# A change to a kernel

A Trainium2 kernel in Tile. Each change is traced through the code before it is run; then its result is given, and at the end why.

## The inputs

From the reference program:

~~~python
D_MODEL = 1024
BATCH = 1
SEQ = 256
DEPTH = 2
GRID_W = 64
CTX_LEN = 256
N_MIXERS = 2
RET_HEADS = 4
RET_QK_DIM = D_MODEL // RET_HEADS
RET_V_DIM = 2 * D_MODEL // RET_HEADS
RET_CHUNK = 128
NAT_HEAD_DIM = 32
NAT_HEADS = D_MODEL // NAT_HEAD_DIM
NAT_WIN_ROWS = 8
NAT_WIN_COLS = 16
MLP_HIDDEN = 4 * D_MODEL
ROPE_BASE = 10000.0
LN_EPS = 1e-5
DN_ALPHA = (2.0 * DEPTH) ** 0.25
DN_BETA = (8.0 * DEPTH) ** -0.25
N_RET_LAYERS = (DEPTH + 1) // 2
N_NAT_LAYERS = DEPTH // 2
kernel_name = 'hybrid_retention_natten_dit'
_drawn_inputs = setup_inputs
def setup_inputs(seed: int = 0) -> dict:
    key = jax.random.key(seed)
    ks = jax.random.split(key, 17)
    f32 = jnp.float32
    def nrm(k, shape, scale):
        return jax.random.normal(k, shape, f32) * scale
    qk_w = RET_HEADS * RET_QK_DIM
    v_w = RET_HEADS * RET_V_DIM
    base_decay = jnp.log(-jnp.log(1.0 - 2.0 ** (-5.0 - jnp.arange(RET_HEADS, dtype=f32))))
    return {
        'x': nrm(ks[0], (BATCH, SEQ, D_MODEL), 1.0),
        'c': nrm(ks[1], (BATCH, D_MODEL), 1.0),
        'ctx': nrm(ks[2], (BATCH, CTX_LEN, D_MODEL), 1.0),
        'c_ctx': nrm(ks[3], (D_MODEL,), 1.0),
        'ada_w': nrm(ks[4], (DEPTH, D_MODEL, 6 * D_MODEL), 0.5 * D_MODEL ** -0.5),
        'ada_b': nrm(ks[5], (DEPTH, 6 * D_MODEL), 0.02),
        'ret_w_in': nrm(ks[6], (N_RET_LAYERS, D_MODEL, 2 * qk_w + 2 * v_w), D_MODEL ** -0.5),
        'ret_w_o': nrm(ks[7], (N_RET_LAYERS, v_w, D_MODEL), DN_BETA * v_w ** -0.5),
        'ret_decay': base_decay + nrm(ks[8], (N_RET_LAYERS, 2, RET_HEADS), 0.1),
        'nat_w_in': nrm(ks[9], (N_NAT_LAYERS, D_MODEL, 3 * D_MODEL), D_MODEL ** -0.5),
        'nat_w_o': nrm(ks[10], (N_NAT_LAYERS, D_MODEL, D_MODEL), DN_BETA * D_MODEL ** -0.5),
        'nat_rpb': nrm(ks[11], (N_NAT_LAYERS, NAT_HEADS, 2 * NAT_WIN_ROWS - 1, 2 * NAT_WIN_COLS - 1), 0.1),
        'mlp_w1': nrm(ks[12], (DEPTH, D_MODEL, MLP_HIDDEN), D_MODEL ** -0.5),
        'mlp_w2': nrm(ks[13], (DEPTH, MLP_HIDDEN, D_MODEL), DN_BETA * MLP_HIDDEN ** -0.5),
        'ln_g': 1.0 + nrm(ks[14], (DEPTH, 2, D_MODEL), 0.02),
        'ln_b': nrm(ks[15], (DEPTH, 2, D_MODEL), 0.02),
    }
def setup_inputs(seed=0):
    import zlib
    import numpy as np
    out = dict(_drawn_inputs(seed))
    spreads = {}
    factors = {'ada_b': 3.274, 'nat_rpb': 64.0}
    for name, (base, spread) in spreads.items():
        noise = np.random.default_rng([zlib.crc32(name.encode()), seed]).standard_normal(out[name].shape)
        drawn = base * np.exp(spread * noise) if base else spread * noise
        out[name] = jnp.asarray(drawn.astype(out[name].dtype))
    for name, factor in factors.items():
        out[name] = (out[name] * factor).astype(out[name].dtype)
    return out
~~~

## The kernel

This version passes the check below. Parts that the changes do not touch are left out, as marked.

~~~python
import math
from contextlib import ExitStack
import numpy as np
import concourse.bass as bass
import concourse.tile as tile
from concourse import mybir
from concourse._compat import with_exitstack
F32 = mybir.dt.float32
F32R = mybir.dt.float32r
AF = mybir.ActivationFunctionType
ALU = mybir.AluOpType
PSUM = bass.MemoryType.PSUM
DRAM = bass.MemoryType.DRAM
P = 128
D = 1024
KC = D // P
NT = 512
NLAT = 256
GRID_W = 64
RH = 4
DK = 256
DV = 512
NH = 32
HD = 32
HID = 4096
EPS = 1e-5
ALPHA = (2.0 * 2) ** 0.25
BIG = 1.0e30
CONST_COLS = {}
def make_consts():
    f = np.float32
    parts = []
    def add(name, a):
        off = sum(p.shape[1] for p in parts)
        CONST_COLS[name] = (off, a.shape[1])
        parts.append(a.astype(f))
# ... lines 37 to 46 left out
    inside = (kc[None, :] >= cs[:, None]) & (kc[None, :] < cs[:, None] + 16)
    add("wmask", np.where(inside, 0.0, BIG))
    inv = f(1.0) / (f(10000.0) ** (np.arange(0, 128, 2, dtype=f) / f(128.0)))
    row = np.arange(NLAT // GRID_W).astype(f)
    col = np.arange(GRID_W).astype(f)
    inv2 = inv[p % 64]
    for nm, ax in (("row", row), ("col", col)):
        ang = (ax[None, :] * inv2[:, None]).astype(f)
        add("cos" + nm, np.cos(ang))
        sg = np.where(p < 64, 1.0, -1.0)[:, None]
        add("sin" + nm, np.sin(ang) * sg)
    base = np.concatenate(parts, axis=1)
    d = (np.arange(384)[None, :] - 128 - p[:, None]).astype(f)
    return np.ascontiguousarray(base, dtype=f), np.ascontiguousarray(d)
CONSTS, DIST = make_consts()
class InOrder:
    def __init__(self, tc, engine, on):
        self.tc, self.engine, self.on = tc, engine, on
    def __getattr__(self, name):
        f = getattr(self.engine, name)
        def call(*args, **kwargs):
            r = f(*args, **kwargs)
            return self.tc.keep_in_program_order(r) if self.on else r
        return call
PIN = {"sync"}
# ... lines 72 to 94 left out
):
    nc = tc.nc
    pe, act, dve, pool, sp = (
        InOrder(tc, getattr(nc, e), e in PIN)
        for e in ("tensor", "scalar", "vector", "gpsimd", "sync")
    )
    ec = ctx.enter_context
    WB = 5
    cpool = ec(tc.tile_pool(name="cpool", bufs=1))
    rawp = ec(tc.tile_pool(name="rawp", bufs=4))
    hip = ec(tc.tile_pool(name="hip", bufs=WB))
    lop = ec(tc.tile_pool(name="lop", bufs=WB))
    smp = ec(tc.tile_pool(name="smp", bufs=4))
    scp = ec(tc.tile_pool(name="scp", bufs=8))
    arena = ec(tc.tile_pool(name="arena", bufs=1))
    dram = ec(tc.tile_pool(name="dram", bufs=1, space=DRAM))
    psp = ec(tc.tile_pool(name="psp", bufs=8, space=PSUM))
    uid = [0]
    def nm(s):
        uid[0] += 1
        return f"{s}_{uid[0]}"
    def bank(s="ps"):
        return psp.tile([P, 512], F32, tag="ps", name=nm(s))
    def slot(i, shape, dt, s):
        return arena.tile(shape, dt, tag=f"s{i}", name=nm(s))
    def scr(s, dt=F32):
        return scp.tile([P, 512], dt, tag="scr", name=nm(s))
    def tsl(t):
        return slice(t * P, (t + 1) * P)
    def split(raw_ap, hi_ap, lo_ap, eng=None):
        act.copy(out=hi_ap, in_=raw_ap)
        (eng or dve).tensor_sub(out=lo_ap, in0=raw_ap, in1=hi_ap.bitcast(F32))
    def mm3(o, a, b, start, stop):
        (ah, al), (bh, bl) = a, b
        pe.matmul(o, lhsT=ah, rhs=bh, start=start, stop=False)
        pe.matmul(o, lhsT=ah, rhs=bl, start=False, stop=False)
        pe.matmul(o, lhsT=al, rhs=bh, start=False, stop=stop)
    specs = []
    def w_rows(wt, r0, nr, c0, ncol):
        specs.append((wt[r0 : r0 + nr, c0 : c0 + ncol], nr // P, ncol))
    WI, WO = ret_w_in[0], ret_w_o[0]
# ... lines 136 to 152 left out
    def spec_w1(l, f0):
        for u in range(2):
            w_rows(mlp_w1[l], 512 * u, 512, f0, 256)
    for hf in range(2):
        for fp in range(8):
            spec_w1(0, hf * 2048 + fp * 256)
        for half in range(2):
            for u in range(8):
                w_rows(mlp_w2[0], hf * 2048 + u * 256, 256, half * 512, 512)
    NW, NWO = nat_w_in[0], nat_w_o[0]
    def spec_nq(base, gp):
        for u in range(2):
            w_rows(NW, 512 * u, 512, base + gp * 256, 256)
    def spec_nv(half):
        for u in range(4):
            w_rows(NW, 256 * u, 256, 2 * D + half * 512, 512)
    for kind, i in (
        ("q", 0), ("q", 1), ("q", 2), ("k", 0), ("v", 0), ("k", 1), ("k", 2), ("v", 1), ("q", 3), ("k", 3)
    ):
        if kind == "v":
            spec_nv(i)
        else:
            spec_nq(D if kind == "k" else 0, i)
    for u in range(4):
        for half in range(2):
# ... lines 178 to 185 left out
    def take(n, ahead=WB):
        first = taken[0]
        while len(units) < min(first + max(n, ahead), len(specs)):
            src, k, ncol = specs[len(units)]
            raw = rawp.tile([P, k, ncol], F32, tag="raw", name=nm("raw"))
            sp.dma_start(out=raw[:], in_=src.rearrange("(k p) n -> p k n", p=P))
            hi = hip.tile([P, k, ncol], F32R, tag="hi", name=nm("hi"))
            lo = lop.tile([P, k, ncol], F32R, tag="lo", name=nm("lo"))
            split(raw[:], hi[:], lo[:])
            units.append((hi, lo))
        taken[0] = first + n
        return units[first : first + n]
    cst = cpool.tile([P, CONSTS.shape[1]], F32, tag="cst", name="cst")
    crow = cpool.tile([96, P], F32, tag="crow", name="crow")
    sp.dma_start(out=crow[0:8, :], in_=c.rearrange("a (k p) -> (a k) p", p=P))
    act.dma_start(out=crow[8:16, :], in_=c_ctx.rearrange("(k p) -> k p", p=P))
    sp.dma_start(out=cst[:], in_=consts)
    act.dma_start(out=crow[16:48, :], in_=ln_g.rearrange("l i (k p) -> (l i k) p", p=P))
    act.dma_start(out=crow[48:80, :], in_=ln_b.rearrange("l i (k p) -> (l i k) p", p=P))
    def cv(name, p0=0, p1=P):
        o, w = CONST_COLS[name]
        return cst[p0:p1, o : o + w]
    ident = cv("ident")
    lnT = cpool.tile([P, 2, 2, 2, KC], F32, tag="lnT", name="lnT")
    cT = cpool.tile([P, KC, 16, 2], F32, tag="cT", name="cT")
    scol = cpool.tile([P, 2, KC], F32, tag="scol", name="scol")
    pc = bank("pc")
    pe.transpose(pc[:, 0:80], crow[0:80, :], ident[0:80, 0:80])
    act.activation(out=scol[:].rearrange("p a k -> p (a k)"), in_=pc[:, 0:16], func=AF.Silu)
    for t in range(2):
        dve.tensor_copy(
            out=cT[:, :, :, t], in_=scol[:, t, :].unsqueeze(2).broadcast_to([P, KC, 16])
        )
    dve.tensor_copy(out=lnT[:].rearrange("p a b c k -> p (a b c k)"), in_=pc[:, 16:80])
    lns = dram.tile([64, P], F32, tag="lns", name="lns")
    lsc = scr("lsc")
    pool.tensor_scalar_mul(out=lsc[0:80, :P], in0=crow[0:80, :], scalar1=ALPHA)
    act.dma_start(out=lns[:], in_=lsc[16:80, :P])
    mhalf = cpool.tile([P, 1], F32, tag="mhalf", name="mhalf")
    dve.memset(mhalf[:], -0.5)
    RR = [cpool.tile([P, 2, D], F32, tag=f"R{t}", name=f"R{t}") for t in range(2)]
    R = [RR[t // 2][:, t % 2, :] for t in range(4)]
    NRPB = NH * 15 * 31
    rpb_copies = dram.tile([64, NRPB], F32, tag="rpbc", name="rpb_copies")
    rpb_base = rpb_copies[:]
    mods = {}
    grow = {}
    for l in range(2):
        for w in range(2):
            mods[l, w] = cpool.tile([P, 2, KC, 2], F32, tag=f"mod{l}{w}", name=f"mod{l}{w}")
            grow[l, w] = dram.tile([2, D], F32, tag=f"grow{l}{w}", name=f"grow{l}{w}")
    def ada_load(l, k, offs):
        raw = rawp.tile([P, 2, 512], F32, tag="raw", name=nm("rawa"))
        w_ap = ada_w[l]
        sp.dma_start(
            out=raw[:],
            in_=bass.AP(
                w_ap.tensor,
                w_ap.offset + k * P * 6 * D + offs[0],
                [[6 * D, P], [offs[1] - offs[0], 2], [1, 512]],
            ),
        )
        return raw
    def ada_quarter_load(i, ss):
        raws = []
        for kh in range(2):
            raw = slot(ss[kh], [P, 2, 4, 256], F32, "rawq")
            for s in range(2):
                w_ap = ada_w[0][512 * kh : 512 * kh + 512, s * D + 256 * i : s * D + 256 * i + 256]
                sp.dma_start(out=raw[:, s], in_=w_ap.rearrange("(k p) n -> p k n", p=P))
            raws.append(raw)
        return raws
    def ada_bias(l, offs, nb):
        brow = smp.tile([P, 256], F32, tag="brow", name=nm("brow"), bufs=1)
        ab = ada_b[l]
        for i in range(2):
            sp.dma_start(
                out=brow[64 * i : 64 * i + 64, :nb],
                in_=bass.AP(ab.tensor, ab.offset + offs[i], [[nb, 2], [0, 32], [1, nb]]),
            )
        return brow
    def ada_mm(pr, k, nb, rhs):
        lhsT = cT[:, k, :, :].rearrange("p a t -> p (a t)")
        for j in range(4):
            pe.matmul(
                pr[32 * j : 32 * j + 32, 0:nb],
                lhsT=lhsT,
                rhs=rhs(j),
                start=(k == 0),
                stop=(k == KC - 1),
                tile_position=(0, 32 * j),
            )
    def ada_columns(l, w, pr, brow, nb, c0):
        ni = nb // P
        row = smp.tile([P, 256], F32, tag="row", name=nm("row"), bufs=1)
        dve.tensor_add(out=row[:, :nb], in0=pr[:, 0:nb], in1=brow[:, :nb])
        for i in range(ni):
            pe.matmul(
                pr[:, 256 + 8 * i : 264 + 8 * i],
                lhsT=row[:, i * P : (i + 1) * P],
                rhs=cv("sel"),
                start=True,
                stop=True,
            )
        m = mods[l, w]
        for s in range(2):
            src = pr[:, 256 : 256 + 8 * ni].rearrange("p (i s j t) -> p s j i t", i=ni, s=2, j=2)[:, s]
            dst = m[:, s, c0 : c0 + 2 * ni, :].rearrange("p (j i) t -> p j i t", i=ni)
            dve.tensor_scalar_add(out=dst, in0=src, scalar1=float(s))
    def bg_stream():
        plan = []
        for l, w, part in (
            [(0, 0, 2), (0, 1, 0), (0, 1, 1), (0, 1, 2)]
            + [(1, 0, 0), (1, 0, 1), (1, 0, 2), (1, 1, 0), (1, 1, 1), (1, 1, 2)]
        ):
            sh, sc, g = 3 * w * D, (3 * w + 1) * D, (3 * w + 2) * D
            offs = (sh + 512 * part, sc + 512 * part) if part < 2 else (g, g + 512)
            for k in range(KC):
                plan.append((l, w, part, offs, k))
        nxt = ada_load(plan[0][0], plan[0][4], plan[0][3])
        yield
        for n, (l, w, part, offs, k) in enumerate(plan):
            raw = nxt
            if n + 1 < len(plan):
                nl, _, _, noffs, nk = plan[n + 1]
                nxt = ada_load(nl, nk, noffs)
            if k == 0:
                brow = ada_bias(l, offs, 256)
                pr = bank("pada")
            ada_mm(pr, k, 256, lambda j: raw[:, j // 2, (j % 2) * 256 : (j % 2 + 1) * 256])
            if k == KC - 1:
                if part < 2:
                    ada_columns(l, w, pr, brow, 256, 4 * part)
                else:
                    row = smp.tile([P, 256], F32, tag="row", name=nm("row"), bufs=1)
                    dve.tensor_add(out=row[:], in0=pr[:, 0:256], in1=brow[:])
                    for j in range(4):
                        act.dma_start(
                            out=grow[l, w][:, 256 * j : 256 * j + 256], in_=row[32 * j : 32 * j + 2, :]
                        )
            yield
    bgs = bg_stream()
    bg_done = [0]
    def bg(n=1):
        for _ in range(n):
            bg_done[0] += 1
            next(bgs, None)
    def bg_until(n):
        while bg_done[0] < n:
            bg()
    def load_gate(l, w, nt=2):
        G = cpool.tile([P, 2, D], F32, tag="G", name=nm("G"))
        gt = grow[l, w]
        for t in range(nt):
            act.dma_start(out=G[:, t, :], in_=gt[t : t + 1, :].broadcast_to([P, D]))
        return G
    hTh = cpool.tile([P, KC, NT], F32R, tag="hTh", name="hTh")
    hTl = cpool.tile([P, KC, NT], F32R, tag="hTl", name="hTl")
    def hs(k, a, b):
        return hTh[:, k, a:b], hTl[:, k, a:b]
    def modulate(src, t, A, B, quick=False):
        pts = []
        for half in range(2):
            pt = bank("pt")
            for i in range(4):
                pe.transpose(pt[:, tsl(i)], src[:, tsl(4 * half + i)], ident)
            pts.append(pt)
        for half in range(2):
            pt = pts[half]
            tmp = scr("aff")
            for i in range(4):
                k = 4 * half + i
                a, b = A[:, k, t // 2 : t // 2 + 1], B[:, k, t // 2 : t // 2 + 1]
                if i % 2 == 0:
                    dve.tensor_scalar(
                        out=tmp[:, tsl(i)], in0=pt[:, tsl(i)], scalar1=a, scalar2=b, op0=ALU.mult, op1=ALU.add
                    )
                else:
                    act.activation(
                        out=tmp[:, tsl(i)], in_=pt[:, tsl(i)], func=AF.Identity, scale=a, bias=b
                    )
            ks = slice(4 * half, 4 * half + 4)
            split(
                tmp[:].rearrange("p (k t) -> p k t", k=4), hTh[:, ks, tsl(t)], hTl[:, ks, tsl(t)],
                pool if t % 2 == 0 and not quick else dve,
            )
    def fold(l_ln, i_ln, l, w):
        AB = smp.tile([P, 2, KC, 2], F32, tag="AB", name=nm("AB"), bufs=1)
        m = mods[l, w]
        g = lnT[:, 0, l_ln, i_ln, :].unsqueeze(2).broadcast_to([P, KC, 2])
        b = lnT[:, 1, l_ln, i_ln, :].unsqueeze(2).broadcast_to([P, KC, 2])
        pool.tensor_mul(out=AB[:, 0], in0=m[:, 1], in1=g)
        pool.tensor_mul(out=AB[:, 1], in0=m[:, 1], in1=b)
        pool.tensor_add(out=AB[:, 1], in0=AB[:, 1], in1=m[:, 0])
        return AB[:, 0], AB[:, 1]
    def ln_tiles(gb, l, i, scaled=True):
        for a in range(2):
            if scaled:
                r = ((a * 2 + l) * 2 + i) * KC
                src = lns[r : r + KC, :].rearrange("(o k) p -> o (k p)", o=1)
            else:
                src = (ln_g, ln_b)[a][l, i : i + 1, :]
            sp.dma_start(out=gb[:, a, :], in_=src.broadcast_to([P, D]))
    def rstd_of(mv):
        r = smp.tile([P, 1], F32, tag="rstd", name=nm("rstd"))
        pool.tensor_scalar_add(out=r[:], in0=mv[:, 1:2], scalar1=EPS)
        pool.tensor_tensor(out=r[:], in0=r[:], in1=mhalf[:], op=ALU.pow)
        return r
    stats = {}
    def stat(t, half):
        if half == 0:
            stats[t] = smp.tile([P, 2, 6], F32, tag="st", name=nm("st"))
        dve.bn_stats(out=stats[t][:, half, :], in_=R[t][:, half * 512 : (half + 1) * 512])
    def normalize(t, xn, quick=False):
        mv = smp.tile([P, 2], F32, tag="mv", name=nm("mv"))
        dve.bn_aggr(out=mv[:], in_=stats[t][:])
        r = rstd_of(mv)
        if quick:
            for half in range(2):
                sl = slice(half * 512, (half + 1) * 512)
                dve.tensor_scalar(
                    out=xn[:, sl], in0=R[t][:, sl], scalar1=mv[:, 0:1], scalar2=r[:],
                    op0=ALU.subtract, op1=ALU.mult,
                )
            return
        nmr = smp.tile([P, 1], F32, tag="nmr", name=nm("nmr"))
        dve.tensor_scalar(
            out=nmr[:], in0=mv[:, 0:1], scalar1=r[:], scalar2=-1.0, op0=ALU.mult, op1=ALU.mult
        )
        act.activation(out=xn, in_=R[t], func=AF.Identity, scale=r[:], bias=nmr[:])
    def residual(t, xn, gb):
        pool.on = True
        pool.tensor_mul(out=R[t], in0=xn, in1=gb[:, 0, :])
        pool.tensor_add(out=R[t], in0=R[t], in1=gb[:, 1, :])
        pool.on = False
    def accumulate(ps, t, half, G, fast=False):
        sl = slice(half * 512, (half + 1) * 512)
        tmp = scr("acc")
        dve.tensor_mul(out=tmp[:], in0=ps[:], in1=G[:, t // 2, sl])
        eng = dve if fast else pool
        eng.tensor_add(out=R[t][:, sl], in0=R[t][:, sl], in1=tmp[:])
    S_TH, S_TL, S_VH, S_VL, S_GS, S_SH, S_SL, S_T0, S_T1 = range(9)
    pq = [bank("pq") for _ in range(2)]
    pv = [bank("pv") for _ in range(4)]
    AQ = ((S_GS, S_SH), (S_SL, S_VH))
    def quarter_loads(i):
        raws = ada_quarter_load(i, AQ[i % 2])
        for a, src in enumerate((x, ctx_in)):
            cols = slice(256 * i, 256 * i + 256)
            sp.dma_start(out=RR[a][:, :, cols], in_=src[0][:, cols].rearrange("(t p) c -> p t c", p=P))
        return raws
    def quarter_ada(pr, raws, kh):
        for k in range(4 * kh, 4 * kh + 4):
            ada_mm(pr, k, P, lambda j: raws[kh][:, j // 2, k - 4 * kh, (j % 2) * P : (j % 2 + 1) * P])
    strips = [slot(S_T0 + i, [P, 2, 2, 384], F32, "strips") for i in range(2)]
    def strip(h):
        return strips[h // 2][:, h % 2]
    def strip_tables():
        lgn = cpool.tile([P, 2, 8], F32, tag="lgn", name="lgn")
# ... lines 445 to 447 left out
        act.activation(out=lgn[:, 0], in_=lgn[:, 0], func=AF.Exp)
        pool.tensor_scalar_mul(out=lgn[:, 0], in0=lgn[:, 0], scalar1=-1.0)
        pool.tensor_scalar_mul(out=lgn[:, 1], in0=lgn[:, 0], scalar1=256.0)
        lgm = cpool.tile([P, 4], F32, tag="lgm", name="lgm")
        pool.tensor_scalar_mul(out=lgm[:], in0=lgn[:, 0, 4:8], scalar1=-1.0)
        dt = slot(S_VL, [P, 5, 384], F32, "dt")
        sp.dma_start(out=dt[:, 0], in_=dist)
        pool.tensor_scalar_max(out=dt[:, 1], in0=dt[:, 0], scalar1=0.0)
        for i, op in ((2, ALU.min), (3, ALU.is_ge), (4, ALU.is_le)):
            pool.tensor_scalar(
                out=dt[:, i], in0=dt[:, 0], scalar1=0.0, scalar2=-1.0 if i == 2 else 1.0 / 16.0,
                op0=op, op1=ALU.mult,
            )
        return lgn, lgm, dt
# ... lines 462 to 477 left out
    for j in range(4):
# ... lines 479 to 485 left out
        )
    pr = bank("pada")
    for kh in range(2):
        quarter_ada(pr, raws, kh)
    for i in range(4):
        ada_columns(0, 0, pr, brows[:, i], P, 2 * i)
        wq = take(1, 2)[0]
        wv = take(1, 1 if i < 3 else WB)[0]
        if i < 3:
            raws = quarter_loads(i + 1)
# ... lines 496 to 498 left out
        for k in (2 * i, 2 * i + 1):
            pt = bank("pt")
            for t in range(4):
                pe.transpose(pt[:, tsl(t)], R[t][:, tsl(k)], ident)
            tmp = scr("aff")
            dve.tensor_scalar(
                out=tmp[:, :NLAT], in0=pt[:, :NLAT], scalar1=m[:, 1, k, 0:1], scalar2=m[:, 0, k, 0:1],
                op0=ALU.mult, op1=ALU.add,
            )
            act.activation(
# ... lines 509 to 511 left out
        for kk in range(2):
            k = 2 * i + kk
            wh, wl = wq
            for dc in range(2):
                mm3(pq[dc][:], (wh[:, kk, tsl(dc)], wl[:, kk, tsl(dc)]), hs(k, 0, NT), k == 0, k == KC - 1)
            wh, wl = wv
            for t in range(4):
                mm3(pv[t][:], hs(k, t * P, (t + 1) * P), (wh[:, kk, :], wl[:, kk, :]), k == 0, k == KC - 1)
        act.on = dve.on = True
        for h in ((), (0,), (1,), (2, 3))[i]:
            make_strip(h, *tabs)
        act.on = dve.on = False
# ... lines 524 to 529 left out
    pe.on = sp.on = False
    cosr = cv("cosrow").unsqueeze(2).broadcast_to([P, 4, 64])
    cosc = cv("coscol").unsqueeze(1).broadcast_to([P, 4, 64])
    def sin_ap(dc, p0, p1):
        if dc == 0:
            return cv("sinrow", p0, p1).unsqueeze(2).broadcast_to([64, 4, 64])
        return cv("sincol", p0, p1).unsqueeze(1).broadcast_to([64, 4, 64])
# ... lines 537 to 550 left out
    def proj_T(th, tl):
        pb = [bank("pq") for _ in range(2)]
        for u in range(2):
            ((wh, wl),) = take(1)
            for dc in range(2):
                for kk in range(4):
                    k = 4 * u + kk
                    mm3(pb[dc][:], (wh[:, kk, tsl(dc)], wl[:, kk, tsl(dc)]), hs(k, 0, NT), k == 0, k == KC - 1)
            bg()
        rotate(pb, th, tl)
    def evac_v(pv, vh, vl):
        for t in range(4):
            act.copy(out=vh[:, t, :], in_=pv[t][:])
            dve.tensor_sub(out=vl[:, t, :], in0=pv[t][:], in1=vh[:, t, :].bitcast(F32))
    G1 = None
    for h in range(RH):
# ... lines 567 to 575 left out
        else:
# ... lines 577 to 580 left out
            vh = slot(S_VH, [P, 4, DV], F32R, "vh")
            vl = slot(S_VL, [P, 4, DV], F32R, "vl")
            pv = [bank("pv") for _ in range(4)]
            for u in range(4):
                ((wh, wl),) = take(1)
                for t in range(4):
                    for kk in range(2):
                        k = 2 * u + kk
                        mm3(pv[t][:], hs(k, t * P, (t + 1) * P), (wh[:, kk, :], wl[:, kk, :]), k == 0, k == KC - 1)
                if u % 2:
                    bg()
            evac_v(pv, vh, vl)
        qh, ql, kh, kl = qkh[:, 0:2], qkl[:, 0:2], qkh[:, 2:4], qkl[:, 2:4]
        gs = slot(S_GS, [P, 4, DV], F32, "gs")
        gu = take(4)
        def gate(t):
            pg = bank("pg")
            for k in range(KC):
                wh, wl = gu[k // 2]
                mm3(pg[:], hs(k, t * P, (t + 1) * P), (wh[:, k % 2, :], wl[:, k % 2, :]), k == 0, k == KC - 1)
                if h == 0 and k == 3:
                    bg()
            return pg
        def masked_scores():
# ... lines 605 to 608 left out
            for sc in range(4):
                w = NT if sc >= 2 else NLAT
                pS = bank("pS")
                for dc in range(2):
                    mm3(
# ... lines 614 to 621 left out
                if sc >= 2:
# ... lines 623 to 626 left out
                    )
                else:
                    dve.tensor_mul(out=tmp[:, :w], in0=pS[:, :w], in1=strip(h)[:, 1, off : off + 256])
                split(tmp[:, :w], hi[:, o : o + w], lo[:, o : o + w])
# ... lines 631 to 633 left out
        if h == 0:
            pg = gate(0)
            act.activation(out=gs[:, 0, :], in_=pg[:], func=AF.Silu)
            S = masked_scores()
            bg()
            pg = gate(1)
            act.activation(out=gs[:, 1, :], in_=pg[:], func=AF.Silu)
        else:
            S = masked_scores()
            for t in range(2):
                pg = gate(t)
                act.activation(out=gs[:, t, :], in_=pg[:], func=AF.Silu)
                bg()
        ons = []
        for t in range(4):
            po = bank("po")
            scs = list(range(4)) if t < 2 else [2, 3]
            for i, sc in enumerate(scs):
                a, b = S[sc]
                mm3(po[:], (a[:, tsl(t)], b[:, tsl(t)]), (vh[:, sc, :], vl[:, sc, :]), i == 0, i == len(scs) - 1)
            bs = smp.tile([P, 6], F32, tag="st", name=nm("bs"))
            dve.bn_stats(out=bs[:], in_=po[:])
            mv = smp.tile([P, 2], F32, tag="mv", name=nm("mv"))
            dve.bn_aggr(out=mv[:], in_=bs[:])
            r = rstd_of(mv)
            on = scr("on")[:] if t < 2 else gs[:, t, :]
            dve.tensor_scalar(
                out=on, in0=po[:], scalar1=mv[:, 0:1], scalar2=r[:], op0=ALU.subtract, op1=ALU.mult
            )
            if t < 2:
                pool.tensor_mul(out=gs[:, t, :], in0=on, in1=gs[:, t, :])
        oh = slot(S_TH, [P, 4, NT], F32R, "oh")
        ol = slot(S_TL, [P, 4, NT], F32R, "ol")
        def to_oT(t):
            pT = bank("pT")
            for i in range(4):
                pe.transpose(pT[:, tsl(i)], gs[:, t, tsl(i)], ident)
            pv_ = pT[:].rearrange("p (k t) -> p k t", k=4)
            act.copy(out=oh[:, :, tsl(t)], in_=pv_)
            dve.tensor_sub(out=ol[:, :, tsl(t)], in0=pv_, in1=oh[:, :, tsl(t)].bitcast(F32))
        for t in (2, 3):
            pg = gate(t)
            sg = scr("sg")
            act.activation(out=sg[:], in_=pg[:], func=AF.Silu)
            pool.tensor_mul(out=gs[:, t, :], in0=sg[:], in1=gs[:, t, :])
            to_oT(t - 2)
            bg()
        if G1 is None:
            bg_until(9)
            G1 = load_gate(0, 0)
        def tok(t, half, us, fast=False):
            pw = bank("pw")
            for k in range(4):
                wh, wl = us[k // 2]
                mm3(pw[:], (oh[:, k, tsl(t)], ol[:, k, tsl(t)]), (wh[:, k % 2, :], wl[:, k % 2, :]), k == 0, k == 3)
            accumulate(pw, t, half, G1, fast)
        if not last:
            for half in range(2):
                us = take(2)
                for t in range(4):
                    tok(t, half, us)
                    if half == 0 and t < 2:
                        to_oT(t + 2)
                    elif t % 2 == 1:
                        bg()
        else:
            bg_until(33)
            wus = take(4)
            wus = (wus[:2], wus[2:])
            gb = slot(S_VL, [P, 2, D], F32, "gb")
            ln_tiles(gb, 0, 0)
            A, B = fold(0, 0, 0, 1)
# ... lines 706 to 720 left out
    def relu_sq(ps, sl, hh, hl):
        w = sl.stop - sl.start
        r = scr("r")
        act.activation(out=r[:, :w], in_=ps[:, sl], func=AF.Relu)
        dve.scalar_tensor_tensor(
            out=r[:, :w], in0=ps[:, sl], scalar=0.0, in1=r[:, :w], op0=ALU.max, op1=ALU.mult
        )
        split(r[:, :w], hh, hl)
    HS = [S_T0, S_T1, S_SH, S_SL, S_TH, S_TL, S_GS, S_VH]
    LAT, ALL, CTX = slice(0, NLAT), slice(0, NT), slice(NLAT, NT)
    def mm1(us, sl, pb):
        for i in range(2):
            for k in range(KC):
                wh, wl = us[k // 4]
                mm3(
                    pb[i][:, sl], (wh[:, k % 4, tsl(i)], wl[:, k % 4, tsl(i)]),
                    hs(k, sl.start, sl.stop), k == 0, k == KC - 1,
                )
    G2 = None
    rpb_flat = nat_rpb.rearrange("a h r c -> a (h r c)")
    for hf in range(2):
        hid = []
        def hslot(fp):
            return slot(HS[fp], [P, 2, 2, NT], F32R, "hid")
        def evac1(pb, sl, ht):
            for i in range(2):
                relu_sq(pb[i], sl, ht[:, i, 0, sl], ht[:, i, 1, sl])
        if hf == 0:
            us = take(4)
            pbs = [[bank("p1") for _ in range(2)] for _ in range(2)]
            hts = [hslot(fp) for fp in range(2)]
            for fp in range(2):
                mm1(us[2 * fp : 2 * fp + 2], LAT, pbs[fp])
                modulate(xns[2 + fp], 2 + fp, A, B)
                evac1(pbs[fp], LAT, hts[fp])
            for t in range(4):
                residual(t, xns[t], gb)
            for fp in range(2):
                mm1(us[2 * fp : 2 * fp + 2], CTX, pbs[fp])
                evac1(pbs[fp], CTX, hts[fp])
            hid += hts
        for fp in range(len(hid), 8):
            ht = hslot(fp)
            pb = [bank("p1") for _ in range(2)]
            us = take(2)
            mm1(us, ALL, pb)
            evac1(pb, ALL, ht)
            hid.append(ht)
            bg(2)
            if hf == 0 and fp < 6:
                ps_ = slice(16 * (fp - 2), 16 * (fp - 1))
                sp.dma_start(out=rpb_copies[ps_, :], in_=rpb_flat.broadcast_to([16, NRPB]))
        if G2 is None:
            G2 = load_gate(0, 1)
        for half in range(2):
            last = hf == 1 and half == 1
            pb = [bank("p2") for _ in range(4)]
            def mm2(t, u, un):
                wh, wl = un
                for kk in range(2):
                    k = 2 * u + kk
                    ht = hid[u]
                    mm3(
                        pb[t][:], (ht[:, kk, 0, tsl(t)], ht[:, kk, 1, tsl(t)]), (wh[:, kk, :], wl[:, kk, :]),
                        k == 0, k == 15,
                    )
            nheld = 4 if last else 0
            for u in range(8 - nheld):
                (un,) = take(1)
                for t in range(4):
                    mm2(t, u, un)
                if u % 2 and hf == 0:
                    bg()
            if not last:
                for t in range(4):
                    accumulate(pb[t], t, half, G2)
                    if hf == 1:
                        stat(t, 0)
                continue
            bg_until(57)
            held = take(4)
            gb = slot(S_VL, [P, 2, D], F32, "gb")
            ln_tiles(gb, 0, 1)
            A, B = fold(0, 1, 1, 0)
            xns = []
            for t in range(4):
                if t % 2 == 0:
                    xn2 = slot(HS[t // 2], [P, 2, D], F32, "xn")
                xns.append(xn2[:, t % 2, :])
                for i in range(4):
                    mm2(t, 4 + i, held[i])
                    if i == 1 and t >= 2:
                        modulate(xns[t - 2], t - 2, A, B)
                accumulate(pb[t], t, 1, G2, fast=True)
                stat(t, 1)
                normalize(t, xns[t])
    QS = -float(HD) ** -0.5
    ZO = 2 * 384
    wm = cv("wmask").unsqueeze(1).broadcast_to([P, 12, 64])
    qds = [dram.tile([4, 2, HD, NLAT], F32, tag=f"qd{g}", name=f"qd{g}") for g in range(8)]
    kds = [dram.tile([4, 2, HD, NT], F32, tag=f"kd{g}", name=f"kd{g}") for g in range(8)]
    N_Q, N_K0, N_K1, N_V, N_B, N_P0, N_P1 = S_GS, S_SH, S_SL, S_TH, S_TL, S_VH, S_T1
    N_OH, N_OL = S_T0, S_VL
    q3 = {}
    k3 = {}
    nq = [0]
    nus = {}
    def project(kind, g):
        w, ds = (NLAT, qds) if kind == "q" else (NT, kds)
        if g % 2 == 0:
            nus[kind] = take(2)
        us = nus[kind]
        i = g % 2
        pb = bank("pn")
        for k in range(KC):
            wh, wl = us[k // 4]
            mm3(pb[:, :w], (wh[:, k % 4, tsl(i)], wl[:, k % 4, tsl(i)]), hs(k, 0, w), k == 0, k == KC - 1)
        hi, lo = scr("nhi", F32R), scr("nlo", F32R)
        if kind == "k":
            act.copy(out=hi[:], in_=pb[:])
            dve.tensor_sub(out=lo[:], in0=pb[:], in1=hi[:].bitcast(F32))
        else:
            tmp = scr("qs")
            dve.tensor_scalar_mul(out=tmp[:, :w], in0=pb[:, :w], scalar1=QS)
# ... lines 845 to 848 left out
    def load_qk(g):
        if not q3t:
            q3t.append(slot(N_Q, [96, 2, 4, NLAT], F32R, "q3"))
        t, d = q3t[0][:, g % 2], qds[g]
        pool.dma_start(out=t[0:32], in_=d[:, 0].rearrange("h p t -> p h t"))
        pool.dma_start(out=t[32:96], in_=d[:].rearrange("h a p t -> (a p) h t"))
        q3[g] = t
        t, d = slot((N_K0, N_K1)[g % 2], [96, 4, NT], F32R, "k3"), kds[g]
        pool.dma_start(out=t[0:64], in_=d[:].rearrange("h a p t -> (a p) h t"))
        pool.dma_start(out=t[64:96], in_=d[:, 0].rearrange("h p t -> p h t"))
        k3[g] = t
    v0 = None
    def vtile(kc, half):
        if half == 0:
            return v0[:, kc, :]
        return R[2 + kc // 2][:, (kc % 2) * 512 : (kc % 2 + 1) * 512]
    vu = [None]
    def project_v(half, t):
        if t == 0:
            vu[0] = take(4)
        ps = bank("pnv")
        for k in range(KC):
            wh, wl = vu[0][k // 2]
            mm3(ps[:], hs(k, t * P, (t + 1) * P), (wh[:, k % 2, :], wl[:, k % 2, :]), k == 0, k == KC - 1)
        act.copy(out=vtile(t, half), in_=ps[:])
    def load_bias(hp):
        if not biases:
            biases["t"] = slot(N_B, [P, 2, ZO + 256], F32, "bias")
            pool.memset(biases["t"][:, :, ZO:], 0.0)
        b = biases["t"][:, hp % 2]
        for r in range(2):
# ... lines 880 to 889 left out
        bv = b[:, 0:ZO].rearrange("p (a c) -> p a c", c=64)
        pool.tensor_sub(out=bv, in0=wm, in1=bv)
        biases[hp] = b
    def bias_ap(b, j, qt):
        o = j * 384 + (2 - 2 * qt) * 64
        base = b[:, o : o + 256]
        return bass.AP(base.tensor, base.offset, [list(base.ap[0]), [ZO - o, 2], [1, 256]])
    biases, sums, Es, pts, RTs = {}, {}, {}, {}, {}
    def scores(g, jp):
        if jp == 0:
            sums[g] = (
                smp.tile([P, 2, 4], F32, tag="mn", name=nm("mn"), bufs=2),
                smp.tile([P, 2, 4], F32, tag="sums", name=nm("sums"), bufs=2),
            )
        mn, sm = sums[g]
        todo = [(j, qt, bank("pqk")) for j in (2 * jp, 2 * jp + 1) for qt in range(2)]
        for j, qt, ps in todo:
            pe.matmul(ps[:], lhsT=q3[g][:, j, tsl(qt)], rhs=k3[g][:, j, :], start=True, stop=True)
        for j, qt, ps in todo:
            s = scr("s")
            dve.tensor_tensor_reduce(
# ... lines 911 to 914 left out
                scalar=3.0e38,
                op0=ALU.add,
                op1=ALU.min,
                accum_out=mn[:, qt, j : j + 1],
# ... lines 919 to 924 left out
    def flip_E(g, jp):
        if jp == 0:
            pts[g] = [slot(i, [P, 2, 4, NLAT], F32, "pt") for i in (N_P0, N_P1)]
        for j in (2 * jp, 2 * jp + 1):
            for qt in range(2):
                pp = bank("ppt")
                for kc in range(4):
                    pe.transpose(pp[:, tsl(kc)], Es[g, qt, j][:, tsl(kc)], ident)
                dst = pts[g][j // 2][:, j % 2, :, tsl(qt)]
                srcv = pp[:].rearrange("p (k t) -> p k t", k=4)
                if qt == 0:
                    act.copy(out=dst, in_=srcv)
                else:
                    dve.tensor_copy(out=dst, in_=srcv)
    oTs = [None]
    def attend(g):
        if g == 0:
            oTs[0] = (
                slot(N_OH, [P, 8, NLAT], F32R, "oTh"),
                slot(N_OL, [P, 8, NLAT], F32R, "oTl"),
            )
        oTh, oTl = oTs[0]
        mn, sm = sums[g]
        rr = smp.tile([P, 2, 4, HD], F32, tag="rr", name=nm("rr"), bufs=1)
        dve.reciprocal(out=sm[:], in_=sm[:])
        dve.tensor_copy(out=rr[:], in_=sm[:].unsqueeze(3).broadcast_to([P, 2, 4, HD]))
        po = bank("pav")
        for qt in range(2):
            pe.transpose(po[:, NLAT + qt * P : NLAT + (qt + 1) * P], rr[:, qt].rearrange("p h d -> p (h d)"), ident)
        rt = scr("rt")
        act.copy(out=rt[:, :NLAT], in_=po[:, NLAT:])
        for kc in range(4):
            for j in range(4):
                pe.matmul(
                    po[32 * j : 32 * j + 32, :NLAT],
                    lhsT=vtile(kc, g // 4)[:, (4 * (g % 4) + j) * HD : (4 * (g % 4) + j + 1) * HD],
                    rhs=pts[g][j // 2][:, j % 2, kc, :],
                    start=(kc == 0),
                    stop=(kc == 3),
                    tile_position=(0, 32 * j),
                )
        dve.tensor_mul(out=rt[:, :NLAT], in0=po[:, :NLAT], in1=rt[:, :NLAT])
        split(rt[:, :NLAT], oTh[:, g, :], oTl[:, g, :])
# ... lines 968 to 984 left out
    def pj(kind, g):
        return lambda: project(kind, g)
    def pvf(half, t):
        return lambda: project_v(half, t)
    V0 = [pvf(0, t) for t in range(4)]
    V1 = [pvf(1, t) for t in range(4)]
    K = {g: pj("k", g) for g in range(8)}
    Q = {g: pj("q", g) for g in range(8)}
    def ada(n):
        return lambda: bg(n)
    pw = {}
    def mmo(t, half, u, un):
        wh, wl = un
        oTh, oTl = oTs[0]
        for kk in range(2):
            k = 2 * u + kk
            mm3(
                pw[t, half][:], (oTh[:, k, tsl(t)], oTl[:, k, tsl(t)]), (wh[:, kk, :], wl[:, kk, :]),
                k == 0, k == KC - 1,
            )
    def wo(u):
        def f():
            for half in range(2):
                (un,) = take(1)
                for t in range(2):
                    if u == 0:
                        pw[t, half] = bank("pnw")
                    mmo(t, half, u, un)
        return f
    def L(g):
        return lambda: load_qk(g)
    FILL = [
        ([V0[1]], [V0[2]], [V0[3]]),
        ([K[2], L(2)], [K[3], L(3)], []),
        ([K[4]], [L(4), K[5]], []),
        ([V1[0]], [V1[1], L(5)], []),
        ([V1[2]], [V1[3]], []),
        ([Q[6], K[6], L(6)], [Q[7], K[7], L(7)], []),
        ([wo(0)], [wo(1)], []),
        ([ada(4)], [wo(2)], [ada(2)]),
    ]
    V0[0]()
    for g in range(8):
        for jp in range(2):
            scores(g, jp)
            if g < 7:
                load_bias(2 * g + 2 + jp)
            for f in FILL[g][jp]:
                f()
            if jp == 0 and g:
                attend(g - 1)
        flip_E(g, 0)
        for f in FILL[g][2]:
            f()
        flip_E(g, 1)
    bg_until(74)
    attend(7)
    xn2 = slot(N_K0, [P, 2, D], F32, "xn")
    gb = slot(N_K1, [P, 2, D], F32, "gb")
    ln_tiles(gb, 1, 0)
    A, B = fold(1, 0, 1, 1)
    us = take(2)
    for t in range(2):
        for half in range(2):
            mmo(t, half, 3, us[half])
            accumulate(pw[t, half], t, half, G1, fast=True)
            stat(t, half)
        normalize(t, xn2[:, t, :], quick=True)
    bg(100)
    for t in range(2):
        modulate(xn2[:, t, :], t, A, B, quick=True)
    for t in range(2):
        residual(t, xn2[:, t, :], gb)
    G2 = load_gate(1, 1, 1)
    HS1 = [N_Q, N_V, N_B, N_P0, N_P1, N_OH, N_OL, N_K1]
    hid = []
    for f4 in range(8):
        ht = slot(HS1[f4], [P, 4, 2, NLAT], F32R, "hid1")
        for f2 in range(2):
            us = take(2)
            pb = [bank("p1") for _ in range(2)]
            mm1(us, LAT, pb)
            for i in range(2):
                relu_sq(pb[i], LAT, ht[:, 2 * f2 + i, 0, :], ht[:, 2 * f2 + i, 1, :])
        hid.append(ht)
    pb = {}
    for t in range(2):
        for half in range(2):
            pb[t, half] = bank("p2")
    def mm2b(t, half, u, un):
        wh, wl = un
        for kk in range(2):
            k = 2 * u + kk
            ht = hid[k // 4]
            mm3(
                pb[t, half][:], (ht[:, k % 4, 0, tsl(t)], ht[:, k % 4, 1, tsl(t)]), (wh[:, kk, :], wl[:, kk, :]),
                k == 0, k == 31,
            )
# ... lines 1083 to 1090 left out
    held = take(4)
    for t in range(2):
# ... lines 1093 to 1098 left out
        mv = smp.tile([P, 2], F32, tag="mv", name=nm("mv"))
        dve.bn_aggr(out=mv[:], in_=stats[t][:])
        r = rstd_of(mv)
        for half in range(2):
            sl = slice(half * 512, (half + 1) * 512)
            dve.scalar_tensor_tensor(
                out=xn[:, sl], in0=R[t][:, sl], scalar=mv[:, 0:1], in1=gb[:, 0, sl],
                op0=ALU.subtract, op1=ALU.mult,
            )
        for half in range(2):
            sl = slice(half * 512, (half + 1) * 512)
            dve.scalar_tensor_tensor(
                out=xn[:, sl], in0=xn[:, sl], scalar=r[:], in1=gb[:, 1, sl], op0=ALU.mult, op1=ALU.add
            )
            sp.dma_start(out=out[0, t * P : (t + 1) * P, sl], in_=xn[:, sl])
_INS = [
# ... lines 1115 to 1117 left out
_OUTS = [((1, 256, 1024), "float32")]
def kernel(**inputs):
# ... lines 1120 to 1128 left out
    for name, a in named:
        arrays[f"in_{name}_dram"] = a
        args.append(nc.dram_tensor(f"in_{name}_dram", a.shape, _mybir.dt.from_np(a.dtype), kind="ExternalInput").ap())
    for i, (shape, dtype) in enumerate(_OUTS):
        dt = _mybir.dt.from_np(_np.dtype(dtype))
        args.append(nc.dram_tensor(f"out_{i}_dram", shape, dt, kind="ExternalOutput").ap())
# ... lines 1135 to 1139 left out
~~~

## The check

Each version is built for the chip and then run in the instruction-level simulator with its race detector on. The run must end, and the outputs must be finite and agree with the reference within bounds. A version can fail by a data race, a semaphore race, a deadlock, NaN or inf, wrong values, a read of memory that it has not written, or a refusal by the build. The simulator fills memory that was never written with NaN and refuses most reads of bytes that still belong to an earlier tile. Tile gives a tile its slot at its first write; tiles of one tag take their slots in the order in which the code first writes them, while other ready work may be reordered; a deadlock over slots is found when the kernel is built.

## Change 1, to the kernel above

~~~diff
--- before.py
+++ after.py
@@ -228,6 +228,9 @@
     NRPB = NH * 15 * 31
     rpb_copies = dram.tile([64, NRPB], F32, tag="rpbc", name="rpb_copies")
     rpb_base = rpb_copies[:]
+    onecol = cpool.tile([P, 33], F32, tag="onecol", name="onecol")
+    pool.memset(onecol[:], 0.0)
+    pool.memset(onecol[:, 1:2], 1.0)
     mods = {}
     grow = {}
     for l in range(2):
@@ -309,10 +312,36 @@
             if n + 1 < len(plan):
                 nl, _, _, noffs, nk = plan[n + 1]
                 nxt = ada_load(nl, nk, noffs)
-            if k == 0:
-                brow = ada_bias(l, offs, 256)
-                pr = bank("pada")
-            ada_mm(pr, k, 256, lambda j: raw[:, j // 2, (j % 2) * 256 : (j % 2 + 1) * 256])
+            if l == 1 and (w, part) != (1, 2):
+                if k == 0:
+                    acc = slot(S_VL, [P, 2, D], F32, "acc")
+                flat = raw[:].rearrange("p a n -> p (a n)")
+                for t in range(2):
+                    if k == 0:
+                        dve.tensor_scalar_mul(out=acc[:, t], in0=flat, scalar1=scol[:, t, k : k + 1])
+                    else:
+                        dve.scalar_tensor_tensor(
+                            out=acc[:, t], in0=flat, scalar=scol[:, t, k : k + 1], in1=acc[:, t],
+                            op0=ALU.mult, op1=ALU.add,
+                        )
+                if k == KC - 1:
+                    brow = ada_bias(l, offs, 256)
+                    pr = bank("pada")
+                    for t in range(2):
+                        for j in range(4):
+                            pe.matmul(
+                                pr[32 * j : 32 * j + 32, 0:256],
+                                lhsT=onecol[:, 1 - t : 33 - t],
+                                rhs=acc[:, t, j * 256 : (j + 1) * 256],
+                                start=(t == 0),
+                                stop=(t == 1),
+                                tile_position=(0, 32 * j),
+                            )
+            else:
+                if k == 0:
+                    brow = ada_bias(l, offs, 256)
+                    pr = bank("pada")
+                ada_mm(pr, k, 256, lambda j: raw[:, j // 2, (j % 2) * 256 : (j % 2 + 1) * 256])
             if k == KC - 1:
                 if part < 2:
                     ada_columns(l, w, pr, brow, 256, 4 * part)
@@ -326,10 +355,12 @@
             yield
     bgs = bg_stream()
     bg_done = [0]
+    bg_max = [33]
     def bg(n=1):
         for _ in range(n):
-            bg_done[0] += 1
-            next(bgs, None)
+            if bg_done[0] < bg_max[0]:
+                bg_done[0] += 1
+                next(bgs, None)
     def bg_until(n):
         while bg_done[0] < n:
             bg()
@@ -759,6 +790,7 @@
                 mm1(us[2 * fp : 2 * fp + 2], CTX, pbs[fp])
                 evac1(pbs[fp], CTX, hts[fp])
             hid += hts
+        bg_max[0] = 73
         for fp in range(len(hid), 8):
             ht = hslot(fp)
             pb = [bank("p1") for _ in range(2)]
@@ -766,7 +798,7 @@
             mm1(us, ALL, pb)
             evac1(pb, ALL, ht)
             hid.append(ht)
-            bg(2)
+            bg(1 + hf)
             if hf == 0 and fp < 6:
                 ps_ = slice(16 * (fp - 2), 16 * (fp - 1))
                 sp.dma_start(out=rpb_copies[ps_, :], in_=rpb_flat.broadcast_to([16, NRPB]))
@@ -789,15 +821,15 @@
                 (un,) = take(1)
                 for t in range(4):
                     mm2(t, u, un)
-                if u % 2 and hf == 0:
-                    bg()
+                bg()
             if not last:
                 for t in range(4):
                     accumulate(pb[t], t, half, G2)
                     if hf == 1:
                         stat(t, 0)
                 continue
-            bg_until(57)
+            bg_until(73)
+            bg_max[0] = 200
             held = take(4)
             gb = slot(S_VL, [P, 2, D], F32, "gb")
             ln_tiles(gb, 0, 1)
@@ -1021,7 +1053,7 @@
         ([V1[2]], [V1[3]], []),
         ([Q[6], K[6], L(6)], [Q[7], K[7], L(7)], []),
         ([wo(0)], [wo(1)], []),
-        ([ada(4)], [wo(2)], [ada(2)]),
+        ([wo(2)], [ada(2)], []),
     ]
     V0[0]()
     for g in range(8):
@@ -1037,7 +1069,7 @@
         for f in FILL[g][2]:
             f()
         flip_E(g, 1)
-    bg_until(74)
+    bg(1)
     attend(7)
     xn2 = slot(N_K0, [P, 2, D], F32, "xn")
     gb = slot(N_K1, [P, 2, D], F32, "gb")
~~~

### Trace

1. Hunks in order.
 - Hunk 1: new `onecol` in `cpool`, [P, 33] F32, two `pool.memset` writes.
 - Hunk 2: in `bg_stream`, five of the layer-1 parts use `acc` (arena tag of `S_VL`, [P, 2, 1024] F32), DVE multiply-adds by `scol`, then 8 matmuls into `pr` at k == 7. The other parts keep `ada_mm`.
 - Hunk 3: `bg_max`, first 33, caps `bg`.
 - Hunk 4: cap becomes 73 before the `fp` loop.
 - Hunk 5: `bg(1 + hf)`.
 - Hunk 6: `bg()` for every `u`; `bg_until(73)`; cap 200.
 - Hunk 7: `FILL[7]` becomes `wo(2)`, then `ada(2)`.
 - Hunk 8: `bg_until(74)` becomes `bg(1)`.

2. `onecol`, writers. `pool.memset(onecol[:], 0.0)` covers all 33 columns, then column 1 is set to 1.0. The overlap is tile-tracked, and each Q7 core rewrites its own partitions. The matmuls read `onecol[:, 1:33]` and `onecol[:, 0:32]`, both 32 wide and written in full. SBUF fp32 operands at 4-byte offsets are legal for TensorE.

3. Space. Arena 9 x 8192 = 73728; `rawp` 4 x 4096 = 16384; `hip` and `lop` 2 x 5 x 4096 = 40960; `scp` 8 x 2048 = 16384; `RR` 16384; `G` 8192; `hTh`/`hTl` 32768. These give 204800 bytes. Small visible `cpool` tiles (`crow` 512, `lnT` 256, `cT` 1024, `scol` 64, mods 512, a few others) give about 2496, `smp` about 3968 with rounding to 32. `cst` has partly hidden columns; with the printed names at their evident widths it is about 1344. The sum is near 212608, and `onecol` adds 132 bytes, 160 if rounded. The Trainium skill (SBUF page) puts the usable size at about 208 KiB, 212992 bytes. The printed figures fit only narrowly, but the total cannot be closed because `make_consts` and some allocations are left out. This stays a risk, not a finding.

4. Plan counting. The first `bg` only loads, so entry n runs at call n + 2. Ten parts of 8 give 80 entries. Part (0,1,2) ends with entry 31 at count 33; (1,0,0) to (1,0,2) end at 57; (1,1,0) and (1,1,1) end with entry 71 at 73; (1,1,2) ends at 81.

5. Can a `bg_until` spin under the cap for ever? `bg_until(9)` and `bg_until(33)` run with cap 33 and both are reachable. After them the count is exactly 33. With cap 73, `hf` = 0 has fp 2..7, 6 calls, to 39. Two halves of 8 `u` reach 55. `hf` = 1 has eight `bg(2)`, to 71. Half 0 reaches 73 at its second `u`; later calls do nothing. `bg_until(73)` returns at once. The loops terminate.

6. Does `acc` collide with `gb` in `S_VL`? Entry 32, first trip, needs count 34, possible only after `bg_max[0] = 73`. That follows the loop `residual(t, xns[t], gb)`, the last printed reader of `gb`. `HS` omits `S_VL`, so no hidden activation tile of layer 0 takes it. Five `acc` tiles follow in turn, each last read by the k == 7 matmuls. The fifth ends at entry 71, before `gb = slot(S_VL, ...)` after `bg_until(73)`. Its 8192 bytes equal those of `gb` and `vl`. Release waits point backward in program order, so no slot cycle forms.

7. A `raw` is loaded ahead at count 33 and stays unread through many `take` calls. Could the 4 `rawp` slots wedge? Only `nxt` is held; slots come from a free pool and three continue to serve the weights. Their `split` readers do not depend on `acc`. The same applies to entry 72's `raw`, held through the neighbourhood layer until count 74.

8. DVE arithmetic. At k = 0, `acc[:, t] = flat * scol[:, t, 0:1]`, so no old slot byte is read. At k = 3 and k = 7 the in-place form adds `flat * scol[:, t, k]`. `scol` is [P, 2, KC], written once by Silu from `pc[:, 0:16]`, with c first and c_ctx second. The pointer scalar is [P, 1] F32. Both tensor inputs begin at partition 0, so the quadrant hang of the Vector page does not arise. `flat` column a*512 + n makes block j equal to `raw[:, j // 2, (j % 2) * 256 ...]`, the same block as in `ada_mm`.

9. Row mapping. For t = 0, `onecol[:, 1:33]` puts its one in m = 0, so row 32j receives the partition sum of `acc[:, 0]`. For t = 1, `onecol[:, 0:32]` puts it in m = 1, row 32j + 1. The other 30 rows get finite zeros. Formerly all 32 rows alternated t = 0, t = 1. Is the missing replication noticed? The gate path reads `row[32 * j : 32 * j + 2, :]`, exactly those two rows. `ada_columns` uses `cv("sel")`, whose definition is left out. Its eight columns are decoded as (s, j, t), fitting a selector of row 64s + 32j + t. An average over replicas would break, but no printed line shows one. The question stays open only on that hidden line.

10. PSUM bits. `start=(t == 0)` clears the bits of quadrant j in this bank and writes 32 rows x 256 columns; t = 1 adds to the same columns. The PSUM page of the Trainium skill makes the zero region bank x written quadrants, so j = 0..3 do not clear one another. Matmuls complete in program order on TensorE. The next `ada_columns` matmuls write columns 256 on, after the DVE read that produces `row`, so data order is carried by `row`.

11. `brow` and `pr` now appear at k == 7 for these parts, before both uses. With four `p2` banks, one `pada` fits in eight. The single `brow` slot is released by the preceding DVE add.

12. Consumers of finished parts. `fold(0, 1, 1, 0)` needs count 49 and runs at 73. `load_gate(0, 1)` needs 33 and has 39. The later layer-1 gate needs 57. `fold(1, 0, 1, 1)` needs 73. All hold.

13. `wo(2)` moves to g = 7, jp = 0, ahead of `attend(6)`. It reads k = 4, 5; `attend(5)` ran at g = 6, jp = 0. The sequence of `take` calls is unchanged. `ada(2)` makes 75 and opens one `pada` bank; `bg(1)` makes 76. Four `pnw`, one `pada` and `attend(7)`'s bank total six; `flip_E` banks are read and freed one by one.

14. `bg(100)` runs to 176, under 200, so entries 75 to 79 complete before `G2 = load_gate(1, 1, 1)`. The gate is written before it is read.

15. Weighing: no fault is certain on the printed lines. The riskiest new access is `acc` in `S_VL`, closed by the cap of 33 that lifts only after `residual(t, xns[t], gb)`. Next come the unreplicated rows through hidden `sel` and the thin space margin. The forecast is that the version should pass.

Verdict before the run: it passes the check (chance of passing: 82 in 100).

### Result

The version passed the check.

## Why change 1 passed

A near version deadlocked:

~~~text
DeadlockException: Deadlock detected!
Tile G_758_4640 (needed by I-4641, InstDMACopy from kernel.py::68) is waiting for a slot of tag 'G' of pool 'cpool' (bufs=1); all of that tag's slots are held by G_167_1102.
Tile brow_778_4755 (needed by I-4756, InstDMACopy from kernel.py::68) is waiting for a slot of tag 'brow' of pool 'smp' (bufs=1); all of that tag's slots are held by brow_694_4232.
Tile vl_519_3148 (needed by I-3282, InstTensorTensor from kernel.py::68) is waiting for a slot of tag 's3' of pool 'arena' (bufs=1); all of that tag's slots are held by acc_515_3126.
[cut]
~~~

From that version to this one:

~~~diff
--- before.py
+++ after.py
@@ -356,11 +356,10 @@
     bgs = bg_stream()
     bg_done = [0]
+    bg_max = [33]
     def bg(n=1):
         for _ in range(n):
-            bg_done[0] += 1
-            next(bgs, None)
-    def bg_until_max(n):
-        if bg_done[0] < n:
-            bg()
+            if bg_done[0] < bg_max[0]:
+                bg_done[0] += 1
+                next(bgs, None)
     def bg_until(n):
         while bg_done[0] < n:
@@ -792,4 +791,5 @@
                 evac1(pbs[fp], CTX, hts[fp])
             hid += hts
+        bg_max[0] = 73
         for fp in range(len(hid), 8):
             ht = hslot(fp)
@@ -822,5 +822,5 @@
                 for t in range(4):
                     mm2(t, u, un)
-                bg_until_max(73)
+                bg()
             if not last:
                 for t in range(4):
@@ -830,4 +830,5 @@
                 continue
             bg_until(73)
+            bg_max[0] = 200
             held = take(4)
             gb = slot(S_VL, [P, 2, D], F32, "gb")
~~~

The change could most easily have broken at `acc = slot(S_VL, [P, 2, D], F32, "acc")`. In retention that one-slot tag also serves `vl` and then `gb`. The line `bg_max = [33]`, tested in `bg`, stops the stream after entry 31, the last before the first `acc`. `bg_max[0] = 73` comes only after `residual(t, xns[t], gb)`. The calls in the `hf` loop then finish the fifth `acc` before the next `gb`; `bg_until(73)` finds the count already at 73.

The near version's `bg` had no cap, so retention's calls could go past 33. Its message says `vl_519_3148`, needed by I-3282, waits for tag `s3`, held by `acc_515_3126`. Index 3 is `S_VL`, and I-3282 is likely the `tensor_sub` in `evac_v`. An `acc` is released only after its matmuls at `k == KC - 1`, up to seven `bg` calls later. Those matmuls write a `pada` bank of tag `ps`, which is first written after the earlier `pT` banks, and those need `po` and so `vl`. That link is likely; the message is cut. The `G` and `brow` waits are likely consequences.

The deciding rule, from the task's slot rules and the message: tiles of a one-slot tag take the slot in written order, so a tile kept open across another's first write makes it wait, and the build deadlocks if the open tile's last read in turn waits for that other tile. In the kernel before the change the stream could pass 33 safely, because `ada_mm` used a PSUM bank and no arena slot.

On a chip. No chip run of this version is shown, and a pass in the simulator leaves that open.

The trace in hindsight. The forecast was right. Step 6 decided it, with the counts of steps 4 and 5: entry 32 needs count 34, the calls give 39, 55, 71 and 73, and the fifth `acc` ends at entry 71. Steps 3 and 9 rested on left-out lines. The pass settles both for the checker: the space sufficed, and `cv("sel")` works with one live row for each t in every quadrant.

To carry over. When background work spread through a kernel starts using an arena tag that other phases own, count its calls to show that each tile opens after the previous owner's last read and finishes before the next owner's first write.
